# A change to a kernel

A Trainium2 kernel in Tile.

## The inputs

From the reference program:

~~~python
D_MODEL = 1024
BATCH = 1
SEQ = 512
DEPTH = 1
CHUNK = 64
GMLP_GROUPS = 8
GMLP_GROUP_DIM = 64
GMLP_WIDTH = GMLP_GROUPS * GMLP_GROUP_DIM
GMLP_BLOCK = 128
DIFF_HEADS = 8
DIFF_QK_DIM = 64
DIFF_V_DIM = 2 * DIFF_QK_DIM
DIFF_QK_WIDTH = DIFF_HEADS * 2 * DIFF_QK_DIM
DIFF_WIDTH = DIFF_HEADS * DIFF_V_DIM
Q_BLOCK = 128
N_GROUPS = 4
EXPERTS_PER_GROUP = 8
N_EXPERTS = N_GROUPS * EXPERTS_PER_GROUP
EXPERT_TOPK = 2
EXPERT_HIDDEN = 512
DISPATCH_BLOCK = 256
ALPHA = (2.0 * DEPTH) ** 0.25
BETA = (8.0 * DEPTH) ** -0.25
LN_EPS = 1e-5
RMS_EPS = 1e-5
OFF_U = 0
OFF_V = OFF_U + GMLP_WIDTH
OFF_Q = OFF_V + GMLP_WIDTH
OFF_K = OFF_Q + DIFF_QK_WIDTH
OFF_VAL = OFF_K + DIFF_QK_WIDTH
OFF_GA = OFF_VAL + DIFF_WIDTH
OFF_GB = OFF_GA + D_MODEL
IN_WIDTH = OFF_GB + D_MODEL
kernel_name = 'hybrid_gmlp_diffattn_hmoe_deepnorm'
~~~

The reference program's inputs, by name, type and shape:

~~~text
x: float32 [1, 512, 1024]
w_in: float32 [1, 1024, 6144]
b_in: float32 [1, 6144]
sg_ln_g: float32 [1, 512]
sg_ln_b: float32 [1, 512]
sg_w: float32 [1, 8, 128, 128]
sg_b: float32 [1, 8, 128]
w_branch_a: float32 [1, 512, 1024]
lam_q1: float32 [1, 64]
lam_k1: float32 [1, 64]
lam_q2: float32 [1, 64]
lam_k2: float32 [1, 64]
subln_g: float32 [1, 128]
w_branch_b: float32 [1, 1024, 1024]
w_out: float32 [1, 1024, 1024]
ln1_g: float32 [1, 1024]
ln1_b: float32 [1, 1024]
w_group: float32 [1, 1024, 4]
b_group: float32 [1, 4]
w_expert: float32 [1, 1024, 32]
b_expert: float32 [1, 32]
w_gate: float32 [1, 32, 1024, 512]
w_up: float32 [1, 32, 1024, 512]
w_down: float32 [1, 32, 512, 1024]
ln2_g: float32 [1, 1024]
ln2_b: float32 [1, 1024]
~~~

## The kernel

This version passes the check below. Parts that the changes do not touch are left out, as marked.

~~~python
import math
from contextlib import ExitStack
import concourse.bass as bass
import concourse.tile as tile
from concourse import mybir
from concourse.bass import ds
from concourse._compat import with_exitstack
F32 = mybir.dt.float32
F32R = mybir.dt.float32r
BF = mybir.dt.bfloat16
F16 = mybir.dt.float16
I32 = mybir.dt.int32
# ... lines 13 to 17 left out
T = 512
D = 1024
NT = 4
HEADS = 8
E = 32
FF = 512
# ... lines 24 to 31 left out
OFF_Q, OFF_K, OFF_VAL, OFF_GA, OFF_GB = 1024, 2048, 3072, 4096, 5120
# ... lines 33 to 35 left out
def hybrid_block(ctx: ExitStack, tc: tile.TileContext, x, w_in, b_in, sg_ln_g, sg_ln_b, sg_w, sg_b,
                 w_branch_a, lam_q1, lam_k1, lam_q2, lam_k2, subln_g, w_branch_b, w_out,
# ... lines 38 to 41 left out
    V, S, G, P = nc.vector, nc.scalar, nc.gpsimd, nc.tensor
    psum = ctx.enter_context(tc.tile_pool(name="psum", bufs=1, space=PS))
    def bank(tag):
        return psum.tile([128, 512], F32, name="ps_" + tag, tag=tag, bufs=4)
# ... lines 46 to 48 left out
    const = ctx.enter_context(tc.tile_pool(name="const", bufs=1, side="left"))
    ident = const.tile([128, 128], F32, name="ident")
    G.memset(ident, 0.0)
    G.affine_select(out=ident, in_=ident, pattern=[[-1, 128]], compare_op=OP.not_equal, fill=1.0,
                    base=0, channel_multiplier=1)
    eps_c = const.tile([128, 1], F32, name="eps_c")
    G.memset(eps_c, EPS)
    def bcast(pool, src, off, n, name, **kw):
        t = pool.tile([128, n], F32, name=name, **kw)
        G.dma_start(t, dram(src, off, [[0, 128], [1, n]]))
        return t
    RS = const.tile([128, NT, E], F32, name="RS")
    O1 = const.tile([128, NT, E], F32, name="O1")
# ... lines 62 to 64 left out
    big = mkpool(ctx, "big", "right")
    def slot(tag, dtype=F32, shape=(128, 4, 512)):
# ... lines 67 to 73 left out
        elif tag[0] == "S":
# ... lines 75 to 78 left out
    def split(src, hi, lo):
        S.copy(hi, src)
        V.tensor_sub(lo, src, hi.bitcast(F32))
    wcount = [0]
    def wunit(parts, nsplit=3):
        return wsplit(wload(parts), nsplit)
    def wload(parts):
        raw = big.tile([128, 2, 512], F32, name="wraw", tag="raw", bufs=2)
        c = 0
        for src, row0, ld, col0, n in parts:
            nc.sync.dma_start(raw[:, :, c:c + n], dram(src, row0 * ld + col0, [[ld, 128], [128 * ld, 2], [1, n]]))
            c += n
        return raw
    def wsplit(raw, nsplit=3):
        w = slot(f"W{wcount[0] % nsplit}", F32R, [128, 2] + list(raw.shape[1:]))
        wcount[0] += 1
        split(raw, w[:, 0], w[:, 1])
        return w[:, 0], w[:, 1]
    def mm3(o, lh, ll, rh, rl, first, last):
        P.matmul(o, lhsT=lh, rhs=rh, start=first, stop=False)
        P.matmul(o, lhsT=lh, rhs=rl, start=False, stop=False)
        P.matmul(o, lhsT=ll, rhs=rh, start=False, stop=last)
    for i in range(2):
        big.tile([128, 2, 512], F32, name="wraw", tag="raw", bufs=2)
    W_ = [slot(f"W{i}", F32R) for i in range(3)]
    X = [slot(f"X{i}", F32R) for i in range(4)]
    O = [slot(f"O{i}") for i in range(4)]
    xT = [(X[d // 2][:, 2 * (d % 2)], X[d // 2][:, 2 * (d % 2) + 1]) for d in range(8)]
    oT = []
# ... lines 108 to 111 left out
    def transpose_x(d, xs):
        pt = bank("w")
        for t in range(NT):
            P.transpose(pt[:, t * 128:(t + 1) * 128], xs[:, t], ident)
        split(pt, *xT[d])
# ... lines 117 to 127 left out
    G.iota(dist, pattern=[[-1, 512]], base=384, channel_multiplier=1, allow_small_or_imprecise_dtypes=True)
    S.activation(dist, dist, AF.Abs)
# ... lines 130 to 137 left out
    bcol = const.tile([128, 49], F32, name="bcol")
    sub8 = const.tile([128, 1], F32, name="sub8")
    def bias_columns():
        pb = bank("w")
        P.transpose(pb[:, :49], brow, ident[:49, :49])
        V.tensor_copy(bcol, pb[:, :49])
        V.tensor_scalar(sub8, bcol[:, 48:49], 1.0 - LAM_INIT, None, op0=OP.mult)
# ... lines 145 to 147 left out
    for i, src in enumerate((lam_q1, lam_k1, lam_q2, lam_k2)):
        G.dma_start(lq[:, i, :], dram(src, 0, [[0, 128], [1, 64]]))
    def lambda_value():
# ... lines 151 to 154 left out
        S.activation(lexp, lsum, AF.Exp)
        V.tensor_scalar(lam, lexp[:, 0:1], lexp[:, 1:2], LAM_INIT, op0=OP.subtract, op1=OP.add)
    unit_list = []
    for u in range(4):
        for k2 in range(4):
            unit_list.append([(w_in, k2 * 256, 6144, OFF_Q + u * 256, 256), (w_in, k2 * 256, 6144, OFF_K + u * 256, 256)])
        unit_list += [u * 8 + k4 for k4 in range(2)]
    for part in (1, 0):
        unit_list += [[(w_in, k2 * 256, 6144, part * 512, 512)] for k2 in range(4)]
    uraw, usplit = {}, {}
    def unit_load(i):
        if i >= len(unit_list) or i in uraw:
            return
        parts = unit_list[i]
        if isinstance(parts, int):
            u, k4 = divmod(parts, 8)
            uraw[i] = big.tile([128, 4, 256], F32, name="wraw", tag="raw", bufs=2)
            nc.sync.dma_start(uraw[i], dram(w_in, k4 * 512 * 6144 + OFF_VAL + u * 256,
                                            [[6144, 128], [128 * 6144, 4], [1, 256]]))
        else:
            uraw[i] = wload(parts)
    steps = []
    def later(n, *fs):
        while len(steps) < n:
            steps.append([])
        steps[n - 1] += fs
    def step():
        if steps:
            for f in steps.pop(0):
                f()
    def unit_hi(i):
        w = slot(f"W{wcount[0] % 3}", F32R, [128, 2] + list(uraw[i].shape[1:]))
        wcount[0] += 1
        S.copy(w[:, 0], uraw[i])
# ... lines 189 to 196 left out
    def project_qk(u):
        acc = [bank("acc") for _ in range(4)]
        xs = {}
        for k2 in range(4):
            i = 6 * u + k2
            if u == 0:
                if k2 == 0:
# ... lines 204 to 211 left out
                if k2 < 2:
                    xs.update({d: load_x(d) for d in range(2 * k2 + 4, 2 * k2 + 6)})
                if k2 < 3:
                    unit_load(k2 + 2)
                    for d in range(2 * k2 + 2, 2 * k2 + 4):
                        transpose_x(d, xs[d])
                if k2 == 2:
                    bias_columns()
            hi, lo = unit(i)
            for c in range(4):
                for kk in range(2):
                    k = 2 * k2 + kk
                    cs = slice(c * 128, (c + 1) * 128)
                    mm3(acc[c], hi[:, kk, cs], lo[:, kk, cs], xT[k][0], xT[k][1], k == 0, k == 7)
                if k2 == 3:
                    take_qk(u, c, acc[c])
                step()
    qk = {}
    def take_qk(u, c, ps):
# ... lines 231 to 235 left out
        hi = qp.tile([128, T], F32R, name="qh" if c < 2 else "kh", bufs=2)
        lo = qp.tile([128, T], F32R, name="ql", bufs=2) if c < 2 else kl
        b = bcol[:, 8 * (1 + c // 2) + h:8 * (1 + c // 2) + h + 1]
        S.activation(hi, ps, AF.Identity, bias=b)
        V.scalar_tensor_tensor(lo, ps, b, hi.bitcast(F32), op0=OP.add, op1=OP.subtract)
        if c < 2:
            moves = ((QS[0:64, 0], hi[0:64]), (QS[64:128, 0], lo[0:64]),
                     (QS[64:128, 1], hi[64:128]), (QS[0:64, 1], lo[64:128]))
        else:
            moves = ((K1[0:64, 0], hi[0:64]), (K1[64:128, 0], hi[0:64]),
                     (K1[0:64, 1], hi[64:128]), (K1[64:128, 1], hi[64:128]))
        for dst, src in moves:
            nc.sync.dma_start(dst.bitcast(F32), src.bitcast(F32))
    def project_v(u):
# ... lines 250 to 252 left out
        raw = [bank("acc") for _ in range(2)]
        for k4 in range(2):
            hi, lo = unit(6 * u + 4 + k4)
            for t in range(NT):
                ts = slice(t * 128, (t + 1) * 128)
                o = raw[t // 2][:, (t % 2) * 256:(t % 2) * 256 + 256]
                for kk in range(4):
                    k = 4 * k4 + kk
                    st = k == 0 and t % 2 == 0
                    P.matmul(o, lhsT=xT[k][0][:, ts], rhs=hi[:, kk], start=st, stop=False, skip_group_check=True)
                    P.matmul(o, lhsT=xT[k][0][:, ts], rhs=lo[:, kk], start=False, stop=False, skip_group_check=True)
                    P.matmul(o, lhsT=xT[k][1][:, ts], rhs=hi[:, kk], start=False, stop=k == 7, skip_group_check=True)
                if k4 == 1 and t % 2:
                    t2 = t // 2
                    vf = qp.tile([128, 2, 256], F32, name="vf", bufs=1)
                    V.tensor_tensor(vf, raw[t2].rearrange("p (t c) -> p t c", t=2),
                                    bv[:, None, :].to_broadcast([128, 2, 256]), op=OP.add)
                    later(1, lambda vf=vf, d=slice(2 * t2, 2 * t2 + 2): split(vf, vh[:, d], vl[:, d]))
# ... lines 271 to 273 left out
    def head_bias(h):
        if h < HEADS:
            biases[h] = ap.tile([128, 512], F32, name="bias", tag="bias")
            G.tensor_scalar(biases[h], dist, -8.0 * 2.0 ** -(h + 1), None, op0=OP.mult)
    o32 = []
    def head_steps(base, h, QS, K1, kl, vh, vl, at_once=False):
# ... lines 280 to 282 left out
        def scores(qt):
            nk = 128 * (qt + 1)
            nm = max(nk, 256)
            qs = slice(qt * 128, (qt + 1) * 128)
            sp = [bank("w"), bank("w")]
            for c in range(2):
                P.matmul(sp[c][:, :nm], lhsT=QS[:, c, qs], rhs=K1[:, c, :nm], start=True, stop=False)
                half = slice(c * 64, c * 64 + 64)
# ... lines 291 to 296 left out
        def exps(qt):
            for c in range(2):
                j = qt * 2 + c
                S.activation(ee[qt][c], ee[qt][c], AF.Exp, bias=small["nmx"][:, j:j + 1], scale=-1.0,
                             accum_out=small["sm"][:, j:j + 1])
        def weights(qt):
            j, ra = slice(qt * 2, qt * 2 + 2), small["ra"]
            V.reciprocal(ra[:, j], small["sm"][:, j])
            V.tensor_scalar(ra[:, qt * 2 + 1:qt * 2 + 2], ra[:, qt * 2 + 1:qt * 2 + 2], lam, -1.0, op0=OP.mult, op1=OP.mult)
        def scale(qt):
            ra = small["ra"]
            S.activation(ee[qt][1], ee[qt][1], AF.Copy, scale=ra[:, qt * 2 + 1:qt * 2 + 2])
# ... lines 309 to 311 left out
        def transposed(g):
            pt = bank("w")
# ... lines 314 to 317 left out
            for i, (qt, kt) in enumerate(blocks):
                P.transpose(pt[:, i * 128:(i + 1) * 128], ee[qt][0][:, kt * 128:(kt + 1) * 128], ident)
# ... lines 320 to 323 left out
        def values():
            small["po"] = po = bank("w")
            vs = slice((h % 2) * 128, (h % 2) * 128 + 128)
            plan = ((0, 0, 0, 512), (1, 1, 0, 384), (2, 2, 256, 256), (3, 2, 0, 256))
            for kt, g, c0, n in plan:
                for i, (l, r) in enumerate(((vh, 0), (vh, 1), (vl, 0))):
                    P.matmul(po[:, 512 - n:], lhsT=l[:, kt, vs], rhs=aT[g][r][:, c0:c0 + n],
                             start=kt == 0 and i == 0, stop=kt == 3 and i == 2)
        def finish_head():
            o32.append(O[2 + h // 4][:, h % 4])
            S.copy(o32[h], small["po"])
# ... lines 335 to 347 left out
        for i, qt in enumerate((3, 2, 1, 0)):
            plan += [(i + n, f(g, qt)) for n, g in ((4, differ), (3, scale), (2, weights), (1, exps))]
        for i, g in enumerate((2, 1, 0)):
# ... lines 351 to 354 left out
    def mean_squares(o32):
        pm = bank("w")
        for r in range(2):
            sq = [ap.tile([128, T], F32, name="sq", tag=tag) for tag in ("e30", "e31", "bias", "sq")]
            for c in range(4):
                S.activation(sq[c], o32[4 * r + c], AF.Square)
# ... lines 361 to 364 left out
    def sublayer_norm(o32, pm):
# ... lines 366 to 379 left out
        S.activation(rinv[:, 0], pm, AF.Sqrt, bias=eps_c)
        V.reciprocal(rinv[:, 0], rinv[:, 0])
        S.copy(rms, rinv[:, 0])
        S.activation(rinv[:, 1], rms.bitcast(F32), AF.Copy, scale=low[:, 0:1])
        V.scalar_tensor_tensor(rms, rinv[:, 0], low[:, 1:2], rinv[:, 1], op0=OP.mult, op1=OP.add)
        on = []
        for h in range(HEADS):
            pb = bank("w")
            P.matmul(pb, lhsT=hsel[:, h], rhs=rms, start=True, stop=True)
            on.append(gp.tile([128, T], F32, name="on", bufs=2))
            V.scalar_tensor_tensor(on[h], o32[h], sub8, pb, op0=OP.mult, op1=OP.mult)
            if h % 2:
                O[h // 2] = slot(f"O{h // 2}", F32R)
                for i in range(2):
                    oT.append((O[h // 2][:, 2 * i], O[h // 2][:, 2 * i + 1]))
                    split(on[h - 1 + i], *oT[-1])
    with tc.manual_schedule():
        head_bias(0)
        for u in range(4):
            project_qk(u)
            if u == 0:
                lambda_value()
            vh, vl = project_v(u)
            if u < 3:
                for j in range(2):
                    head_steps(12 * j, 2 * u + j, *qk.pop(2 * u + j), vh, vl)
            else:
                head_steps(0, 6, *qk.pop(6), vh, vl)
    def project_uv(part, dst, manual):
        if part == 0:
            ms.append(mean_squares(o32))
        acc = [bank("acc") for _ in range(NT)]
        buv = bcast(gp1, b_in, part * 512, 512, "buv")
        for k2 in range(4):
            hi, lo = unit(24 + 4 * (1 - part) + k2)
            for t in range(NT):
                ts = slice(t * 128, (t + 1) * 128)
                for kk in range(2):
                    k = 2 * k2 + kk
                    mm3(acc[t], xT[k][0][:, ts], xT[k][1][:, ts], hi[:, kk], lo[:, kk], k == 0, k == 7)
                step()
        for t in range(NT):
            V.tensor_tensor(dst[:, t], acc[t], buv, op=OP.add)
            S.activation(dst[:, t], dst[:, t], AF.Gelu)
    ms = []
    with tc.manual_schedule():
        project_uv(1, vv, True)
        while steps:
            step()
# ... lines 429 to 435 stand in the diff
    zT = [(Z[f // 2][:, 2 * (f % 2)], Z[f // 2][:, 2 * (f % 2) + 1]) for f in range(4)]
    slot("E0")
    gm = ExitStack()
    gp = mkpool(gm, "gp", "left")
    sublayer_norm(o32, pm)
    if "oT" in dbg:
        for h in range(HEADS):
            nc.sync.dma_start(dbg["oT"][h], oT[h][0].bitcast(F32))
            nc.sync.dma_start(dbg["oTl"][h], oT[h][1].bitcast(F32))
    sgg = bcast(gp, sg_ln_g, 0, 512, "sgg")
    sgb = bcast(gp, sg_ln_b, 0, 512, "sgb")
    bsr = gp.tile([8, 128], F32, name="bsr")
    G.dma_start(bsr, sg_b[0])
    pb = bank("w")
    P.transpose(pb[:, :8], bsr, ident[:8, :8])
    bs = gp.tile([128, 8], F32, name="bs")
    V.tensor_copy(bs, pb[:, :8])
    wsr = gp.tile([128, 8, 128], F32, name="wsr")
    nc.sync.dma_start(wsr, sg_w[0].rearrange("g t s -> t g s"))
    G.memset(wsr[0:64, :, 64:128], 0.0)
    wsT = []
    for g in range(2):
        pt = bank("w")
        for i in range(4):
            P.transpose(pt[:, i * 128:(i + 1) * 128], wsr[:, 4 * g + i, :], ident)
        th = gp.tile([128, 4, 128], F32R, name=f"wsh{g}")
        tl = gp.tile([128, 4, 128], F32R, name=f"wsl{g}")
        split(pt.rearrange("p (a b) -> p a b", a=4), th, tl)
        wsT.append((th, tl))
    vvh = gp.tile([128, NT, 512], F32R, name="vvh")
    vvl = gp.tile([128, NT, 512], F32R, name="vvl")
    def norm_stats(pool, src, nchunk, name):
        st = pool.tile([128, nchunk, 6], F32, name=name + "st", bufs=2)
        for i in range(nchunk):
            V.bn_stats(st[:, i], src[:, i * 512:(i + 1) * 512])
        return norm_finish(pool, st, name)
    def norm_finish(pool, st, name):
        mv = pool.tile([128, 2], F32, name=name + "mv", bufs=2)
        V.bn_aggr(mv, st)
        rstd = pool.tile([128, 1], F32, name=name + "rstd", bufs=2)
        S.activation(rstd, mv[:, 1:2], AF.Sqrt, bias=eps_c)
        V.reciprocal(rstd, rstd)
        return mv[:, 0:1], rstd
    for t in range(NT):
        mean, rstd = norm_stats(gp, vv[:, t], 1, "sg")
# ... lines 481 to 483 left out
    for g in range(8):
        pm = bank("w")
        gs = slice(g * 64, (g + 1) * 64)
        po = pm[:, :256].rearrange("p (n c) -> p n c", n=4)
        mm3(po, wsT[g // 4][0][:, g % 4], wsT[g // 4][1][:, g % 4], vvh[:, :, gs], vvl[:, :, gs], True, True)
        V.scalar_tensor_tensor(vv[:, :, gs], po, bs[:, g:g + 1], uu[:, :, gs], op0=OP.add, op1=OP.mult)
    for f in range(4):
        pt = bank("w")
        for t in range(NT):
            P.transpose(pt[:, t * 128:(t + 1) * 128], vv[:, t, f * 128:(f + 1) * 128], ident)
        split(pt, *zT[f])
    if "zT" in dbg:
        for f in range(4):
            nc.sync.dma_start(dbg["zT"][f], zT[f][0].bitcast(F32))
            nc.sync.dma_start(dbg["zTl"][f], zT[f][1].bitcast(F32))
# ... lines 499 to 504 left out
    S_ = [slot(f"S{i}", F32R) for i in range(4)]
# ... lines 506 to 512 left out
    rp1 = mkpool(p4, "rp1", "left")
    rz = mkpool(p4, "rz", "left")
    def big4(i, name, shape=(128, 2, T)):
        return (rp1 if i else rp0).tile(list(shape), F32, name=name, tag=f"t{i}")
    big4(0, "part")
    LA = rq.tile([128, NT, 40], F32, name="LA")
    M8 = rq.tile([128, NT, 2, 8], F32, name="M8")
    wb = rq.tile([128, NT, E], F32, name="wb")
    gx = rq.tile([128, NT, 8], F32, name="gx")
    gw = rq.tile([128, 3, NT], F32, name="gw")
    G.memset(LA, -BIG)
    ring = ["E0", "E1", "E2", "O0", "O1", "O2", "O3", "Z0", "Z1", "X0", "X1", "X2", "X3", "S0", "S1"]
    chunks = {}
    NP = E // 2
    order = [(p, c) for p in range(NP - 2) for c in range(12)]
    for cs in ((0, 8), (8, 10), (10, 12)):
        order += [(p, c) for p in (NP - 2, NP - 1) for c in range(*cs)]
    where = {pc: i for i, pc in enumerate(order)}
    def chunk_load(dst, i, kk):
        p, c = order[i]
        if c < 8:
            src = dram((w_gate, w_up)[c // 4], (2 * p * D + 256 * (c % 4) + 128 * kk) * FF,
                       [[FF, 128], [D * FF, 2], [1, FF]])
        elif p < NP - 1 or c < 10:
            src = dram(w_down, (2 * p * FF + 256 * (c % 2) + 128 * kk) * D + 512 * ((c - 8) // 2),
                       [[D, 128], [FF * D, 2], [1, 512]])
        else:
            for j in range(2):
                nc.sync.dma_start(dst[:, j].rearrange("p (k c) -> p k c", k=4),
                                  dram(w_down, (2 * p + j) * FF * D + 512 + 256 * (c - 10) + 128 * kk,
                                       [[D, 128], [128 * D, 4], [1, 128]]))
            return
        nc.sync.dma_start(dst, src)
    held = {}
    def halves(tag):
        if tag not in held:
            if tag == "raw":
                held[tag] = [big.tile([128, 2, 512], F32, name="craw", tag="raw", bufs=2) for _ in range(2)]
            else:
                c = slot(tag, F32, (128, 2, 2, 512))
                held[tag] = [c[:, kk] for kk in range(2)]
        return held[tag]
    def load_chunks(i0, i1):
        for i in range(i0, min(i1, 12 * (E // 2))):
            if i not in chunks:
                chunks[i] = halves(ring[i % len(ring)])
                for kk in range(2):
# ... lines 560 to 583 stand in the diff
    G.iota(eid, pattern=[[1, E]], base=0, channel_multiplier=0, allow_small_or_imprecise_dtypes=True)
    grp = const.tile([128, E], F32, name="grp")
    G.iota(grp.rearrange("p (g e) -> p g e", g=4), pattern=[[1, 4], [0, 8]], base=0, channel_multiplier=0,
           allow_small_or_imprecise_dtypes=True)
    io1 = const.tile([128, CAP], F32, name="io1")
    G.iota(io1, pattern=[[1, CAP]], base=1, channel_multiplier=0, allow_small_or_imprecise_dtypes=True)
    ones_b = const.tile([128, 128], BF, name="ones_b")
    G.memset(ones_b, 1.0)
    tri = const.tile([128, 128], BF, name="tri")
    G.affine_select(out=tri, in_=ones_b, pattern=[[1, 128]], compare_op=OP.is_gt, fill=0.0, base=0,
                    channel_multiplier=-1)
    sel = const.tile([128, NT, E], BF, name="sel")
    identb = const.tile([128, 128], F16, name="identb")
    V.tensor_copy(identb, ident)
    aux = const.tile([128, NT, E // 2, 8], F16, name="aux")
    for t in range(NT):
        G.memset(aux[:, t, :, 1], float(128 * t))
    G.iota(aux[:, :, :, 0], pattern=[[0, NT], [0, E // 2]], base=1, channel_multiplier=1,
           allow_small_or_imprecise_dtypes=True)
    wr = rz.tile([128, 8, 100], F32, name="wr")
    G.memset(wr, 0.0)
    nc.sync.dma_start(wr[:, :, 32:36], dram(w_group, 0, [[4, 128], [512, 8], [1, 4]]))
    nc.sync.dma_start(wr[:, :, 0:32], dram(w_expert, 0, [[32, 128], [128 * 32, 8], [1, 32]]))
    tmp = big4(2, "tmp")[:, 0]
    gbr, ones_f, br = tmp[0:16, 0:128], tmp[:, 128:256], tmp[:, 256:292]
    G.dma_start(gbr[0:8], dram(ln1_g, 0, [[128, 8], [1, 128]]))
# ... lines 610 to 656 stand in the diff
    lg = [lgb0[:, 0], mv.tile([128, 512], F32, name="lg1", tag="ohT")]
    lb = [lgb0[:, 1], mv.tile([128, 512], F32, name="lb1", tag="tok1")]
    for n in range(2):
        for v, src in ((lg[n], ln1_g), (lb[n], ln1_b)):
# ... lines 661 to 679 stand in the diff
            mm3(acc[t], sT[k][0][:, ts], sT[k][1][:, ts], hi[:, kk], lo[:, kk], k == 0, k == 7)
    def residual(acc, n, t):
        hn = h[t][:, n * 512:(n + 1) * 512]
        V.scalar_tensor_tensor(hn, hn, ALPHA, acc[t], op0=OP.mult, op1=OP.add)
    def stats(n, t):
        V.bn_stats(st1[t][:, n], h[t][:, n * 512:(n + 1) * 512])
    def transposes(n, t):
        pt = bank("acc")
        for i in range(4):
            P.transpose(pt[:, i * 128:(i + 1) * 128], h[t][:, n * 512 + i * 128:n * 512 + (i + 1) * 128], ident)
        if t % 2 == 0:
            hTs[n, t // 2] = big4(2 if n else 1 - t // 2, "hT", (128, 2, 4, 128))
        hT = hTs[n, t // 2][:, t % 2]
        S.copy(hT, pt.rearrange("p (a b) -> p a b", a=4))
        return hT
    def norm_scalars(pool, st, name):
        mv = pool.tile([128, 2], F32, name=name + "mv", bufs=2)
        V.bn_aggr(mv, st)
        rstd = pool.tile([128, 1], F32, name=name + "rstd", bufs=2)
        S.activation(rstd, mv[:, 1:2], AF.Sqrt, bias=eps_c)
        V.reciprocal(rstd, rstd)
        nb = pool.tile([128, 1], F32, name=name + "nb", bufs=2)
        V.tensor_scalar(nb, mv[:, 0:1], rstd, -1.0, op0=OP.mult, op1=OP.mult)
        return rstd, nb
    def logits_mm(t, hT1):
        pl = bank("acc")
        for d in range(8):
            src = hT0[t] if d < 4 else hT1
            P.matmul(pl[:, :36], lhsT=src[:, d % 4], rhs=wr[:, d, 0:36], start=d == 0, stop=d == 7)
        return pl
    def choose(t, pl, rstd, u):
        L, m8, o1 = LA[:, t], M8[:, t], O1[:, t]
        V.scalar_tensor_tensor(L[:, :36], pl[:, :36], rstd, u, op0=OP.mult, op1=OP.add)
        if "L" in dbg:
            nc.sync.dma_start(dbg["L"][t], L[:, :36])
        i8 = rq.tile([128, 2, 8], U32, name="i8", bufs=2)
        M = rq.tile([128, E], F32, name="M", bufs=2)
        V.max(out=m8[:, 0], in_=L[:, 32:40])
        V.max_index(out=i8[:, 0], in_max=m8[:, 0], in_values=L[:, 32:40])
        V.tensor_scalar(M, grp, i8[:, 0, 0:1], -BIG, op0=OP.not_equal, op1=OP.mult)
        V.tensor_add(M, M, L[:, 0:32])
        V.max(out=m8[:, 1], in_=M)
        V.max_index(out=i8[:, 1], in_max=m8[:, 1], in_values=M)
        V.tensor_scalar(o1, eid, i8[:, 1, 0:1], None, op0=OP.is_equal)
        V.scalar_tensor_tensor(sel[:, t], eid, i8[:, 1, 1:2], o1, op0=OP.is_equal, op1=OP.add)
    def rank_mm(t):
        pr = bank("acc")
# ... lines 727 to 734 left out
    def evacuate(pg, first=False):
        shape = (128, 8, 128)
        xe = big4(0, "xe", shape) if first else mv.tile(list(shape), F32, name="xe", tag="xh")
        for d in range(8):
            src = pg[d // 4][:, (d % 4) * 128:(d % 4 + 1) * 128]
            g, b = gbc[:, 0 if first else 1, d:d + 1], gbc[:, 2, d:d + 1]
            if d < 4:
                S.activation(xe[:, d], src, AF.Identity, bias=b, scale=g)
            else:
                V.tensor_scalar(xe[:, d], src, g, b, op0=OP.mult, op1=OP.add)
        return xe
    def gather0_mm(pg, t):
        for d in range(8):
            P.matmul(pg[d // 4][:, (d % 4) * 128:(d % 4 + 1) * 128], lhsT=h[t][:, d * 128:(d + 1) * 128],
                     rhs=oh0[:, t], start=d % 4 == 0 and t == 0, stop=t == NT - 1,
                     skip_group_check=True)
    def gate_exps():
        V.tensor_tensor(gx[:, :, 0:4], LA[:, :, 32:36], M8[:, :, 0, 0:1].to_broadcast([128, NT, 4]), op=OP.subtract)
        V.tensor_sub(gx[:, :, 4:5], M8[:, :, 1, 1:2], M8[:, :, 1, 0:1])
        S.activation(gx[:, :, 0:5], gx[:, :, 0:5], AF.Exp)
        S.activation(warm, eps_c, AF.Silu)
    def gate_weights():
        gs, w1, w2 = [gw[:, i] for i in range(3)]
        V.tensor_reduce(gs, gx[:, :, 0:4], axis=AX, op=OP.add)
        ex = gx[:, :, 4]
        V.scalar_tensor_tensor(w1, ex, 1.0, gs, op0=OP.add, op1=OP.mult)
        V.reciprocal(w1, w1)
        V.tensor_mul(w2, w1, ex)
        V.tensor_sub(wb, sel, O1)
        V.tensor_mul(wb, wb, w2[:, :, None].to_broadcast([128, NT, E]))
        V.tensor_mul(O1, O1, w1[:, :, None].to_broadcast([128, NT, E]))
        V.tensor_add(Wm, O1, wb)
        flat = lambda v: v.rearrange("p t e -> p (t e)")
        ax = aux.rearrange("p t q j -> p (t q) j")[:, :, 2:8].rearrange("p q (e j) -> p q e j", j=3)
        wv, rv = [flat(v).rearrange("p (q e) -> p q e", e=2) for v in (Wm, wb)]
        V.tensor_scalar(ax[:, :, :, 0], wv, WSCALE, None, op0=OP.mult)
        V.scalar_tensor_tensor(rv, wv, WSCALE, ax[:, :, :, 0], op0=OP.mult, op1=OP.subtract)
        V.tensor_copy(ax[:, :, :, 1], rv)
        V.tensor_sub(ax[:, :, :, 2], rv, ax[:, :, :, 1])
    def norm1(t):
        rstd, nb = norm_scalars(rq, st1[t], "l1")
        u = rq.tile([128, 36], F32, name="u", bufs=2)
# ... lines 777 to 803 stand in the diff
        load_chunks(13, 17)
        ready, hT1, pl = {}, {}, {}
        def half1(t):
            hT1[t] = transposes(1, t)
            ready[t] = norm1(t)
        def rank_of(t):
            rank(t, rank_mm(t))
        for t in range(NT):
            out_proj(acc1, 6, t)
            if t >= 1:
                half1(t - 1)
            out_proj(acc1, 7, t)
            if t >= 1:
                pl[t - 1] = logits_mm(t - 1, hT1[t - 1])
            residual(acc1, 1, t)
            stats(1, t)
            if t >= 1:
                if t == 2:
                    oh0 = rq.tile([128, NT, CAP * 2], F32, name="oh0")
                if t >= 2:
                    rank_of(t - 2)
                choose(t - 1, pl[t - 1], *ready[t - 1])
        load_chunks(17, 19)
        t = NT - 1
        pg = [bank("w"), bank("w")]
        half1(t)
        gather0_mm(pg, 0)
        pl[t] = logits_mm(t, hT1[t])
        rank_of(t - 1)
        choose(t, pl[t], *ready[t])
        gather0_mm(pg, 1)
        gather0_mm(pg, 2)
        rank_of(t)
        gather0_mm(pg, 3)
        xe = evacuate(pg, True)
        gate_exps()
    def gate_up(p, xe, filler=None):
        pg, pu = bank("acc"), bank("acc")
        for o, base in ((pg, 0), (pu, 4)):
            for k in range(8):
                if filler and base and k % 2:
# ... lines 845 to 849 left out
        if p:
            done = where[p, 7] + 1
            load_chunks(done - 8 + AHEAD, done + AHEAD)
        return pg, pu
    with tc.manual_schedule():
        gu = gate_up(0, xe)
        gate_weights()
    ring += ["E4", "E3"]
    AHEAD = len(ring)
# ... lines 859 to 863 left out
    HS = [sTp.tile([128, 4, D], F16, name=f"hs{i}", tag=f"S{2 + i}") for i in range(2)]
# ... lines 865 to 870 left out
    def split_h(t):
        hs[t] = [HS[t // 2][:, 2 * (t % 2) + j] for j in range(2)]
        S.activation(hs[t][0], h[t], AF.Copy, scale=HSCALE)
        V.scalar_tensor_tensor(hs[t][1], h[t], HSCALE, hs[t][0], op0=OP.mult, op1=OP.subtract)
    def scale_h(eng, t, n):
        cs = slice(n * 512, (n + 1) * 512)
        eng.tensor_mul(y[t][:, cs], h[t][:, cs], lg[n])
        eng.tensor_add(y[t][:, cs], y[t][:, cs], lb[n])
# ... lines 879 to 890 left out
    def slot_info(p, ohf, tag="w"):
        pi = bank(tag)
# ... lines 893 to 902 left out
        V.tensor_scalar(ohT, tok1, tid, None, op0=OP.is_equal)
        return ohT
    def glu(pg, pu, scale=1.0 / WSCALE):
        sl = mw.tile([128, FF], F32, name="sl", tag="olo")
        S.activation(sl, pg, AF.Silu)
        V.scalar_tensor_tensor(sl, sl, scale, pu, op0=OP.mult, op1=OP.mult)
        return sl
    def glu_transpose(sl, tag="w", hT=None):
        pt = bank(tag)
        for f in range(4):
            P.transpose(pt[:, f * 128:(f + 1) * 128], sl[:, f * 128:(f + 1) * 128], ident)
        if hT is None:
            hT = mv.tile([128, 4, 128], F32, name="hT", tag="xh")
        S.copy(hT, pt.rearrange("p (a b) -> p a b", a=4))
        return hT
    def down_mm(p, n, hT, ks=range(4), po=None):
        if po is None:
            po = bank("acc")
# ... lines 921 to 926 left out
    def down(p, n, hT, ws):
# ... lines 928 to 930 left out
        S.activation(oh, po, AF.Copy, scale=ws)
        V.scalar_tensor_tensor(ol, po, ws, oh.bitcast(F32), op0=OP.mult, op1=OP.subtract)
        return oh, ol
    def combine(p, n, ohT, oh, ol):
        pcs = [bank("w") for _ in range(NT)]
        for i, o in enumerate((oh, ol)):
# ... lines 937 to 941 left out
    def overflow():
        mx = nc.values_load(cnti[0:1, E:E + 1], min_val=0, max_val=T)
        with tc.If(mx > CAP):
# ... lines 945 to 948 left out
            with tc.For_i(0, E, 1) as e:
                V.tensor_scalar(ecur, ecur, -1.0, None, op0=OP.add)
                ce = nc.values_load(cnti[0:1, ds(e, 1)], min_val=0, max_val=T)
                with tc.If(ce > CAP):
                    for t in range(NT):
# ... lines 954 to 956 left out
                        pgu = [bank("acc"), bank("acc")]
                        for d2 in range(2):
                            hx = mw.tile([128, 4, 128], F32, name="hx", tag="ohi")
                            pt = bank("w")
# ... lines 961 to 969 left out
                            for i in range(4):
                                k = 4 * d2 + i
                                for src, o in ((w_gate, pgu[0]), (w_up, pgu[1])):
                                    for c in range(2):
                                        cs = slice(c * 256, (c + 1) * 256)
                                        w = mw.tile([128, 1, 256], F32, name="ow")
                                        G.dma_start(w, src[0][ds(e, 1), k * 128:(k + 1) * 128, cs]
                                                    .rearrange("o p f -> p o f"))
                                        P.matmul(o[:, cs], lhsT=hx[:, i], rhs=w[:, 0],
                                                 start=k == 0 and c == 0, stop=k == 7, skip_group_check=True)
                        aT = glu_transpose(glu(*pgu, 1.0), hT=mv.tile([128, 4, 128], F32, name="aT", tag="ohT"))
                        for n in range(2):
                            po = bank("acc")
                            for k in range(4):
                                for c in range(2):
                                    cs = slice(n * 512 + c * 256, n * 512 + (c + 1) * 256)
                                    w = mw.tile([128, 1, 256], F32, name="ow")
                                    G.dma_start(w, w_down[0][ds(e, 1), k * 128:(k + 1) * 128, cs]
# ... lines 988 to 994 left out
    def counts():
        pn = bank("w")
# ... lines 997 to 1001 left out
    def ln2_params():
        l2 = halves(ring[12 * (E // 2) % len(ring)])
        for i, src in enumerate((ln2_g, ln2_b)):
            nc.sync.dma_start(l2[i], dram(src, 0, [[0, 128], [512, 2], [1, 512]]))
        return l2
    def y_banks():
        pc = [bank("w") for _ in range(NT)]
        return pc, lambda t: P.matmul(pc[t], lhsT=ident, rhs=y[t][:, 512:], start=True, stop=False,
                                      skip_group_check=True)
    def pair(p, gu, ohf, nxt):
        tid, ws = slot_info(p, ohf)
        sl = glu(*gu)
        pg = [bank("acc"), bank("acc")]
# ... lines 1015 to 1022 left out
        load_chunks(12 * p + 8 + AHEAD, 12 * (p + 1) + AHEAD)
# ... lines 1024 to 1032 left out
    def last_pairs(gu, ohf, nxt):
        pp = (NP - 2, NP - 1)
        l2 = ln2_params()
        spare = [ring[(12 * NP + i) % len(ring)] for i in range(1, 5)]
        for tag in spare:
            held.pop(tag, None)
# ... lines 1039 to 1054 left out
        def split_out(p, n, po, cs):
            oh, ol = [v[:, cs] for v in ov[p, n]]
            S.activation(oh, po[:, cs], AF.Copy, scale=ws[p])
            V.scalar_tensor_tensor(ol, po[:, cs], ws[p], oh.bitcast(F32), op0=OP.mult, op1=OP.subtract)
        pg = [bank("acc"), bank("acc")]
        expand(pp[0], gu, ohf, "w", lambda: gather_mm(pg, nxt, 0, 8))
        xe = evacuate(pg)
        pc, preload = y_banks()
        gu = gate_up(pp[1], xe, preload)
        S.activation(warm2, eps_c, AF.Silu)
        expand(pp[1], gu, nxt, "acc")
        S.activation(warm2, eps_c, AF.Sqrt)
        full = slice(0, 512)
        p0 = {}
        def combine0(ps, ts, ending):
            for t in ts:
                if t not in p0:
                    p0[t] = bank("acc")
            for p in ps:
# ... lines 1074 to 1080 left out
        def combine1(p, cs, stop=False):
            for h in range(2):
                for t in range(NT):
                    P.matmul(pc[t][:, cs], lhsT=ohT[p][:, t * 128:(t + 1) * 128], rhs=ov[p, 1][h][:, cs],
                             start=False, stop=stop and h == 1, skip_group_check=True)
        def columns(po, m):
            p = pp[1]
            cs = slice(m * 128, (m + 1) * 128)
            for k in range(4):
                for j in range(2):
                    P.matmul(po[j * 64:(j + 1) * 64, cs], lhsT=hT[p][:, k, j * 64:(j + 1) * 64],
# ... lines 1092 to 1104 left out
        most, rest = slice(0, 256), slice(256, 512)
        po = [bank("acc"), bank("acc")]
# ... lines 1107 to 1115 left out
        finish(l2, pc)
    def finish(l2, pc):
        mv2 = mw.tile([128, NT, 2], F32, name="mv2")
        sc = mw.tile([128, NT, 2], F32, name="sc")
        z = slot(ring[(12 * NP + 5) % len(ring)])
        diag = slot(ring[(12 * NP + 6) % len(ring)], F32, (128, 16, 128))
        pz = [bank("acc") for _ in range(NT)]
        def shift(t):
            P.matmul(pz[t], lhsT=ident, rhs=l2[1][:, 1], start=True, stop=False, skip_group_check=True)
        def aggregate(t):
            V.bn_aggr(mv2[:, t], st2[t])
            S.activation(sc[:, t, 0:1], mv2[:, t, 1:2], AF.Sqrt, bias=eps_c)
        def scaled(t):
            V.scalar_tensor_tensor(z[:, t], pc[t], mv2[:, t, 0:1], l2[0][:, 1], op0=OP.subtract, op1=OP.mult)
        def offset(t):
            V.tensor_scalar(sc[:, t, 1:2], mv2[:, t, 0:1], sc[:, t, 0:1], -1.0, op0=OP.mult, op1=OP.mult)
        def normal(t):
            yn = y[t][:, 0:512]
            S.activation(yn, yn, AF.Identity, bias=sc[:, t, 1:2], scale=sc[:, t, 0:1])
        def affine(eng, t, cs=slice(0, 512)):
            yn = y[t][:, cs]
            eng.tensor_mul(yn, yn, l2[0][:, 0, cs])
            eng.tensor_add(yn, yn, l2[1][:, 0, cs])
        def first(t):
            yn = y[t][:, 0:512]
            nc.sync.dma_start(out[0, t * 128:(t + 1) * 128, 0:512], yn)
        def second(t):
            P.matmul(pz[t], lhsT=diag[:, t], rhs=z[:, t], start=False, stop=True, skip_group_check=True)
            S.copy(y[t][:, 512:], pz[t])
            nc.sync.dma_start(out[0, t * 128:(t + 1) * 128, 512:], y[t][:, 512:])
        shift(0)
        for t in range(NT):
            V.bn_stats(st2[t][:, 1], pc[t])
# ... lines 1149 to 1157 left out
            S.activation(diag[:, t], ident, AF.Copy, scale=sc[:, t, 0:1])
            if t == 0:
                normal(0)
                affine(G, 0)
                first(0)
# ... lines 1163 to 1166 left out
            if t == 2:
                affine(G, 1)
                first(1)
        a, b = slice(0, 256), slice(256, 512)
# ... lines 1171 to 1176 left out
        first(3)
        first(2)
    with tc.manual_schedule():
        load_chunks(0, AHEAD + 8)
# ... lines 1181 to 1189 left out
        G.iota(tok1, pattern=[[1, T]], base=1, channel_multiplier=0, allow_small_or_imprecise_dtypes=True)
# ... lines 1191 to 1196 left out
    with tc.manual_schedule():
# ... lines 1198 to 1201 left out
_INS = ['x', 'w_in', 'b_in', 'sg_ln_g', 'sg_ln_b', 'sg_w', 'sg_b', 'w_branch_a', 'lam_q1', 'lam_k1', 'lam_q2',
        'lam_k2', 'subln_g', 'w_branch_b', 'w_out', 'ln1_g', 'ln1_b', 'w_group', 'b_group', 'w_expert', 'b_expert',
        'w_gate', 'w_up', 'w_down', 'ln2_g', 'ln2_b']
_OUTS = [((1, 512, 1024), 'float32')]
def kernel(**inputs):
# ... lines 1207 to 1211 left out
    for name in _INS:
        a = _np.ascontiguousarray(inputs[name])
        arrays[f"in_{name}_dram"] = a
        args.append(nc.dram_tensor(f"in_{name}_dram", a.shape, mybir.dt.from_np(a.dtype), kind="ExternalInput").ap())
    for i, (shape, dtype) in enumerate(_OUTS):
        dt = mybir.dt.from_np(_np.dtype(dtype))
        args.append(nc.dram_tensor(f"out_{i}_dram", shape, dt, kind="ExternalOutput").ap())
# ... lines 1219 to 1221 left out
    got = tuple(r.results[0][f"out_{i}_dram"] for i in range(len(_OUTS)))
    return got[0]
~~~

## The check

Each version is built for the chip and then run in the instruction-level simulator with its race detector on. The run must end, and the outputs must be finite and agree with the reference within bounds. A version can fail by a data race, a semaphore race, a deadlock, NaN or inf, wrong values, a read of memory that it has not written, or a refusal by the build. The simulator fills memory that was never written with NaN and refuses most reads of bytes that still belong to an earlier tile. Tile gives a tile its slot at its first write; tiles of one tag take their slots in the order in which the code first writes them, while other ready work may be reordered; a deadlock over slots is found when the kernel is built. The race detector takes semaphore waits and drains, with what follows from them, as order. Queue order serves between TensorE's matmuls and transposes, except in the row-tile case below; on another engine it does not order a compute instruction's write after an earlier compute instruction's read, whatever the distance. It also counts as data races, when nothing orders them, two engines on one PSUM bank and 32-partition quadrant, reads included; two matmuls from different row tiles of one tiling mode into one bank and quadrant; and two Pool instructions in which different Q7 cores both read or both write the same 16 partitions, the cores being counted from each operand's start partition. Most reads of SBUF or PSUM bytes last written under another tensor's name are refused, padding included.

## Change 1, to the kernel above

~~~diff
--- before.py
+++ after.py
@@ -429,7 +429,7 @@
     head_steps(0, 7, *qk.pop(7), vh, vl, True)
     project_uv(0, uu, False)
     pm = ms[0]
-    gate_units = [wunit([(w_in, k2 * 256, 6144, OFF_GB, 512)]) for k2 in range(2)]
+    gate_units = [wunit([(w_in, k2 * 256, 6144, OFF_GB, 512)]) for k2 in range(3)]
     att.close()
     late = mkpool(ctx, "late", "right")
     Z = [slot(f"Z{i}", F32R) for i in range(2)]
@@ -560,24 +560,34 @@
                     chunk_load(chunks[i][kk], i, kk)
     def chunk(p, r, j, k):
         return chunks[where[p, r + k // 2]][k % 2][:, j]
-    stream = [None]
-    def load_unit(parts):
-        raw = wload(parts)
-        if stream[0] is not None:
-            if 9 <= stream[0] < 19:
-                load_chunks(stream[0] - 6, stream[0] - 5)
-            stream[0] += 1
-        return raw
-    def fm_product(src, ld, col0, kt, rhs, tag, units=()):
-        acc = [bank(tag) for _ in range(4)]
-        for k2 in range(kt // 2):
-            hi, lo = units[k2] if k2 < len(units) else wsplit(load_unit([(src, k2 * 256, ld, col0, 512)]))
-            for c in range(4):
-                cs = slice(c * 128, (c + 1) * 128)
-                for kk in range(2):
-                    k = 2 * k2 + kk
-                    mm3(acc[c], hi[:, kk, cs], lo[:, kk, cs], rhs[k][0], rhs[k][1], k == 0, k == kt - 1)
-        return acc
+    front = [(w_in, k2 * 256, 6144, OFF_GB, 512) for k2 in range(3, 4)]
+    for n in range(2):
+        if n:
+            front += [(w_in, k2 * 256, 6144, OFF_GB + 512, 512) for k2 in range(4)]
+        front += [(w_branch_b, k2 * 256, 1024, n * 512, 512) for k2 in range(4)]
+        front += [(w_branch_a, k2 * 256, 1024, n * 512, 512) for k2 in range(2)]
+        front += [(w_in, k2 * 256, 6144, OFF_GA + n * 512, 512) for k2 in range(4)]
+    w_out0 = len(front)
+    front += [(w_out, (v % 4) * 256, 1024, (v // 4) * 512, 512) for v in range(8)]
+    raws, units = {}, {}
+    def front_load(i):
+        if i < len(front):
+            raws[i] = wload([front[i]])
+            c = i - w_out0 + 8
+            if 3 <= c < 13:
+                load_chunks(c, c + 1)
+    def front_split(i):
+        if i < len(front):
+            v = i - w_out0
+            if v >= 5:
+                ring.append(f"W{wcount[0] % 3}")
+            if v == 7:
+                ring.insert(-2, "raw")
+            units[i] = wsplit(raws.pop(i))
+    def front_unit(i):
+        front_split(i + 2)
+        front_load(i + 4)
+        return units[i]
     desc = const.tile([128, 32], F32, name="desc")
     G.iota(desc, pattern=[[-1, 32]], base=32, channel_multiplier=0, allow_small_or_imprecise_dtypes=True)
     eid = const.tile([128, E], F32, name="eid")
@@ -610,47 +620,76 @@
     G.dma_start(gbr[8:16], dram(ln1_b, 0, [[128, 8], [1, 128]]))
     G.dma_start(br[:, 32:36], dram(b_group, 0, [[0, 128], [1, 4]]))
     G.dma_start(br[:, 0:32], dram(b_expert, 0, [[0, 128], [1, 32]]))
+    G.memset(ones_f, 1.0)
     rs_, rc_ = rq.tile([128, 36], F32, name="rs"), rq.tile([128, 36], F32, name="rc")
     gbc = const.tile([128, 3, 8], F32, name="gbc")
     def fold_router():
-        pgb = bank("acc")
+        pgb = bank("w")
         P.transpose(pgb[:, :16], gbr, ident[:16, :16])
         V.tensor_copy(gbc[:, 0], pgb[:, 0:8])
         V.tensor_scalar(gbc[:, 1], gbc[:, 0], 1.0 / HSCALE, None, op0=OP.mult)
         V.tensor_copy(gbc[:, 2], pgb[:, 8:16])
         V.tensor_tensor(wr[:, :, 64:100], wr[:, :, 0:36], gbc[:, 2, :, None].to_broadcast([128, 8, 36]), op=OP.mult)
         V.tensor_tensor(wr[:, :, 0:36], wr[:, :, 0:36], gbc[:, 0, :, None].to_broadcast([128, 8, 36]), op=OP.mult)
-        G.memset(ones_f, 1.0)
-        psc = bank("acc")
+    def router_sums():
+        psc = bank("w")
         for d in range(8):
             P.matmul(psc[:, :100], lhsT=ones_f, rhs=wr[:, d], start=d == 0, stop=d == 7)
         V.tensor_copy(rs_, psc[:, 0:36])
         V.tensor_add(rc_, psc[:, 64:100], br)
-    for n in range(2):
-        if n == 1:
-            stream[0] = 0
-            load_chunks(0, 3)
-            for t in range(NT):
-                nc.sync.dma_start(h[t], x[0, t * 128:(t + 1) * 128, :])
+    def fm_product(us, rhs, tag, done=None, between={}):
+        acc = [bank(tag) for _ in range(4)]
+        for k2, u in enumerate(us):
+            hi, lo = u if isinstance(u, tuple) else front_unit(u)
+            for c in range(4):
+                cs = slice(c * 128, (c + 1) * 128)
+                for kk in range(2):
+                    k = 2 * k2 + kk
+                    mm3(acc[c], hi[:, kk, cs], lo[:, kk, cs], rhs[k][0], rhs[k][1], k == 0, k == len(rhs) - 1)
+                if k2 == len(us) - 1 and done:
+                    done(c, acc[c])
+                if (k2, c) in between:
+                    between[k2, c]()
+        return acc
+    def branches(n, between):
         part = [big4(c, f"part{c}") for c in range(2)]
         pc = [part[c // 2][:, c % 2] for c in range(4)]
-        gate = fm_product(w_in, 6144, OFF_GB + n * 512, 8, xT, "acc", () if n else gate_units)
-        for c in range(4):
-            S.activation(pc[c], gate[c], AF.Sigmoid, bias=bcol[:, 40 + 4 * n + c:41 + 4 * n + c])
-        prod = fm_product(w_branch_b, 1024, n * 512, 8, oT, "w")
-        for c in range(4):
-            V.tensor_mul(pc[c], pc[c], prod[c])
-        if n == 0:
-            fold_router()
-        prod = fm_product(w_branch_a, 1024, n * 512, 4, zT, "acc")
-        gate = fm_product(w_in, 6144, OFF_GA + n * 512, 8, xT, "w")
+        at = 11 * n
+        def gate_b(c, ps):
+            S.activation(pc[c], ps, AF.Sigmoid, bias=bcol[:, 40 + 4 * n + c:41 + 4 * n + c])
+        def branch_b(c, ps):
+            V.tensor_mul(pc[c], pc[c], ps)
+        fm_product(range(at, at + 4) if n else gate_units + [units[0]], xT, "acc", gate_b)
+        at += 4 if n else 1
+        yield
+        fm_product(range(at, at + 4), oT, "w", branch_b)
+        prod = fm_product(range(at + 4, at + 6), zT, "acc", None, between)
         sgt = big4(2, "sg")
-        for c in range(4):
+        def gate_a(c, ps):
             sg = sgt[:, c % 2]
-            S.activation(sg, gate[c], AF.Sigmoid, bias=bcol[:, 32 + 4 * n + c:33 + 4 * n + c])
+            S.activation(sg, ps, AF.Sigmoid, bias=bcol[:, 32 + 4 * n + c:33 + 4 * n + c])
             V.tensor_mul(sg, sg, prod[c])
             V.tensor_add(pc[c], pc[c], sg)
             split(pc[c], *sT[4 * n + c])
+        fm_product(range(at + 6, at + 10), xT, "w", gate_a)
+    front_load(0)
+    front_split(0)
+    front_load(1)
+    front_load(2)
+    first = branches(0, {(0, 1): fold_router, (1, 1): router_sums})
+    next(first)
+    front_split(1)
+    front_load(3)
+    front_split(2)
+    front_load(4)
+    with tc.manual_schedule():
+        for _ in first:
+            pass
+        load_chunks(0, 3)
+        for t in range(NT):
+            nc.sync.dma_start(h[t], x[0, t * 128:(t + 1) * 128, :])
+        for _ in branches(1, {}):
+            pass
     st1 = [rq.tile([128, 2, 6], F32, name=f"st1{t}") for t in range(NT)]
     warm = const.tile([128, 1], F32, name="warm")
     lgb0 = mv.tile([128, 2, 512], F32, name="lgb0", tag="xh")
@@ -661,19 +700,8 @@
             G.dma_start(v, dram(src, n * 512, [[0, 128], [1, 512]]))
             G.tensor_scalar(v, v, ALPHA, None, op0=OP.mult)
     hT0, hTs = {}, {}
-    raws, units = {}, {}
-    def w_out_load(v):
-        if v < 8:
-            raws[v] = load_unit([(w_out, (v % 4) * 256, 1024, (v // 4) * 512, 512)])
-    def w_out_split(v):
-        if v < 8:
-            if v >= 5:
-                ring.append(f"W{wcount[0] % 3}")
-            if v == 7:
-                ring.insert(-2, "raw")
-            units[v] = wsplit(raws.pop(v))
     def out_proj(acc, v, t):
-        hi, lo = units[v]
+        hi, lo = units[w_out0 + v]
         ts = slice(t * 128, (t + 1) * 128)
         for kk in range(2):
             k = 2 * (v % 4) + kk
@@ -777,27 +805,20 @@
         V.scalar_tensor_tensor(u, rs_, nb, rc_, op0=OP.mult, op1=OP.add)
         S.activation(h[t], h[t], AF.Identity, bias=nb, scale=rstd)
         return rstd, u
-    for v in range(2):
-        w_out_load(v)
-    w_out_split(0)
-    w_out_load(2)
-    w_out_split(1)
-    w_out_load(3)
     with tc.manual_schedule():
         S.activation(warm, eps_c, AF.Sqrt)
         acc0 = [bank("acc") for _ in range(NT)]
         for v in range(4):
-            w_out_split(v + 2)
-            w_out_load(v + 4)
+            front_unit(w_out0 + v)
             for t in range(NT):
                 out_proj(acc0, v, t)
         acc1 = [bank("w") for _ in range(NT)]
-        w_out_split(6)
+        front_split(w_out0 + 6)
         for t in range(NT):
             out_proj(acc1, 4, t)
             residual(acc0, 0, t)
             stats(0, t)
-        w_out_split(7)
+        front_split(w_out0 + 7)
         for t in range(NT):
             out_proj(acc1, 5, t)
             hT0[t] = transposes(0, t)
~~~

### Trace

1. Hunks in diff order.
 - `gate_units`: three W units instead of two (tags W0 to W2, `raw`).
 - `load_unit`, `stream` and the old `fm_product` become `front`, `front_load`, `front_split` and `front_unit`: raw, W and ring tags, chunk indices.
 - `fold_router` splits in two: banks move from "acc" to "w", and the `ones_f` memset moves earlier.
 - `fm_product` gains `done` and `between`; the loop over n becomes a generator `branches`, mostly under `manual_schedule`, with a prologue.
 - `w_out_load` and `w_out_split` go; `out_proj` reads `units[w_out0 + v]`, and the last phase calls `front_unit` and `front_split`.

2. Index table. `front` starts with one GB unit (k2=3). For n=0 come 4 of branch_b, 2 of branch_a and 4 of GA: indices 1-4, 5-6, 7-10. For n=1: GB 11-14, branch_b 15-18, branch_a 19-20, GA 21-24. So `w_out0` = 25 and the list ends at 33. In `branches`, n=0 starts at 0, adds 1, then uses `range(1, 5)`, `range(5, 7)`, `range(7, 11)`. For n=1 `at` = 11, then 15, with ranges 15-18, 19-20, 21-24. Every consumer matches its weights. `k == len(rhs) - 1` gives 7 for xT and oT and 3 for zT, which two units cover.

3. Raw slots, `bufs=2`. Prologue: load 0, split 0, load 1, load 2 (takes raw 0's slot, after split 0), split 1, load 3, split 2, load 4. Left outstanding: 3 and 4. `front_unit(1)`: split 3, load 5. `front_unit(12)`: split 14, load 16. `front_unit(28)`: split 30, load 32. Each load follows the split that frees its slot, and DMA order on the sync queue matches use.

4. W slots inside the manual part, three tags in rotation. `front_unit(i)` splits i+2 into the tag of unit i-1, whose matmuls the code has already written. At i=1, unit 3 takes the tag of unit 0, read by the GB product before the `yield`. At i=25, unit 27 takes that of unit 24, read by the last GA product. Splits 31 and 32 take the tags of 28 and 29: split 31 comes after the acc0 loop, and split 32 follows `out_proj(acc1, 4, t)`, which read unit 29. No queue waits on something behind itself.

5. The prologue is different. Does `front_split(0)` deadlock? Three gate units occupy all three W tags, so unit 0 is the fourth split and reuses the tag of `gate_units[0]`. Its `S.copy` stands in the code before `next(first)` emits the matmuls that read `gate_units[0]`. In a manual region this order would put a wait ahead of its cause in code order. Here `front_load(0)` through the first `front_load(4)` stand outside `tc.manual_schedule()`, as does the GB product up to the `yield`. There other ready work may be reordered. The k2=0 matmuls need only xT, `gate_units[0]` and "acc" banks, the latter evacuated in `project_uv` by `V.tensor_tensor(dst[:, t], acc[t], buv, ...)`. None depends on split 0. They run, the W slot is released, split 0 follows, then load 2, then the k2=3 matmuls. Write order within the tag stays code order: gate unit 0, then unit 0. Splits 1 and 2 stand after the product that reads gate units 1 and 2. The cycle does not form.

6. Chunk prefetches on sync in manual code. `c = i - w_out0 + 8`, so c=3 is i=20, issued by `front_unit(16)`. Ring[3] is "O0", holding oT 0 and 1, read by unit 15: already coded. c=4 (O1) comes at `front_unit(17)`, after unit 16 reads oT 2,3. c=6 (O3) at 19, after unit 18. c=7 (Z0) at 20, after unit 19 reads zT 0,1. c=8 (Z1) at 21, after 20. c=9 (X0) at 22, after 21 reads xT 0,1. c=11 (X2) at 24, after 23. c=12 (X3) at `front_unit(25)`, after 24. Every slot's last reader precedes its DMA in code by exactly one unit, so the sync queue cannot block behind a matmul that needs a later load. c=13 is refused by `< 13`, and `load_chunks(13, 17)` takes over. The old counter gave `stream - 6` with w_out unit v at 14+v, that is, chunk 8+v: the same number.

7. Ring edits. `v >= 5` appends at splits 30, 31 and 32, and v=7 inserts "raw" at -2, as the removed function did. No chunk is indexed between v=5 and v=7, because c=12 was issued earlier with 15 entries. The tag name follows `wcount` before the split increments it, so a changed phase of `wcount` renames tags consistently.

8. Banks. branch_b holds four "w" banks until `V.tensor_mul(pc[c], pc[c], ps)`. `fold_router` at (0, 1) takes "w" while branch_a accumulates in "acc"; its V copies read it out. `router_sums` at (1, 1) takes the next "w". The GA product then takes four "w" tiles, waiting only for reads already queued. Groups open in "acc" are untouched by writes to "w" banks, and the Trainium skill's PSUM page keeps zero regions within a bank. `done(c, acc[c])` reads bank c while TensorE writes other banks, so no collision arises.

9. `tmp` under tag t2: `gbr`, `br` and `ones_f` are columns 0:128, 256:292 and 128:256. The memset is now automatic, before any reader, and its write covers all 128 partitions of what `router_sums` loads. `sgt = big4(2, "sg")` is first written in `gate_a`, after `router_sums` has read `br` and `ones_f`. `rs_` and `rc_` are written before `norm1` reads them.

10. `part` tiles for n=1 retake t0 and t1. Their first write is `gate_b`'s Sigmoid; the last old readers are the splits to `sT[c]` in n=0's `gate_a`, earlier in code. `S` waits on V, V on PE, and nothing points back.

11. `load_chunks(0, 3)` and the h loads follow the n=0 branches under manual order. The pools for h and E stand in left-out lines; nothing printed shows them sharing a tag with an operand of n=1.

12. Python names: the generator body runs at `next(first)`, after `units[0]` exists; `isinstance(u, tuple)` matches what `wsplit` returns. `first` inside `finish` is local there. No new operand form appears, so legality is unchanged.

13. Forecast: no printed line yields a fault. The riskiest access is split 0's write into the slot of `gate_units[0]` ahead of its readers; what closes it is that the k2=0 matmuls, which read it, do not depend on split 0. Residual doubt lies in the unseen pool layout of step 11. The version is expected to pass.

Verdict before the run: it passes the check (chance of passing: 79 in 100).

### Result

The version passed the check.

## Why change 1 passed

A near version deadlocked:

~~~text
DeadlockException: Deadlock detected!
Tile sX0_3709 (needed by I-3710, InstDMACopy from kernel.py::545) is waiting for a slot of tag 'X0' of pool 'big' (bufs=1); all of that tag's slots are held by sX0_82.
Tile sX1_3717 (needed by I-3718, InstDMACopy from kernel.py::545) is waiting for a slot of tag 'X1' of pool 'big' (bufs=1); all of that tag's slots are held by sX1_83.
Tile sX2_3725 (needed by I-3726, InstDMACopy from kernel.py::545) is waiting for a slot of tag 'X2' of pool 'big' (bufs=1); all of that tag's slots are held by sX2_84.
[cut]
~~~

From that version to this one (the hunks that bear on the fault; 3 others are left out):

~~~diff
--- before.py
+++ after.py
@@ -611,8 +621,9 @@
     G.dma_start(br[:, 32:36], dram(b_group, 0, [[0, 128], [1, 4]]))
     G.dma_start(br[:, 0:32], dram(b_expert, 0, [[0, 128], [1, 32]]))
+    G.memset(ones_f, 1.0)
     rs_, rc_ = rq.tile([128, 36], F32, name="rs"), rq.tile([128, 36], F32, name="rc")
     gbc = const.tile([128, 3, 8], F32, name="gbc")
     def fold_router():
-        pgb = bank("acc")
+        pgb = bank("w")
         P.transpose(pgb[:, :16], gbr, ident[:16, :16])
         V.tensor_copy(gbc[:, 0], pgb[:, 0:8])
@@ -621,35 +632,63 @@
         V.tensor_tensor(wr[:, :, 64:100], wr[:, :, 0:36], gbc[:, 2, :, None].to_broadcast([128, 8, 36]), op=OP.mult)
         V.tensor_tensor(wr[:, :, 0:36], wr[:, :, 0:36], gbc[:, 0, :, None].to_broadcast([128, 8, 36]), op=OP.mult)
-        G.memset(ones_f, 1.0)
-        psc = bank("acc")
+    def router_sums():
+        psc = bank("w")
         for d in range(8):
             P.matmul(psc[:, :100], lhsT=ones_f, rhs=wr[:, d], start=d == 0, stop=d == 7)
         V.tensor_copy(rs_, psc[:, 0:36])
         V.tensor_add(rc_, psc[:, 64:100], br)
-    for n in range(2):
-        if n == 1:
-            stream[0] = 0
-            load_chunks(0, 3)
-            for t in range(NT):
-                nc.sync.dma_start(h[t], x[0, t * 128:(t + 1) * 128, :])
+    def fm_product(us, rhs, tag, done=None, between={}):
+        acc = [bank(tag) for _ in range(4)]
+        for k2, u in enumerate(us):
+            hi, lo = u if isinstance(u, tuple) else front_unit(u)
+            for c in range(4):
+                cs = slice(c * 128, (c + 1) * 128)
+                for kk in range(2):
+                    k = 2 * k2 + kk
+                    mm3(acc[c], hi[:, kk, cs], lo[:, kk, cs], rhs[k][0], rhs[k][1], k == 0, k == len(rhs) - 1)
+                if k2 == len(us) - 1 and done:
+                    done(c, acc[c])
+                if (k2, c) in between:
+                    between[k2, c]()
+        return acc
+    def branches(n, between):
         part = [big4(c, f"part{c}") for c in range(2)]
         pc = [part[c // 2][:, c % 2] for c in range(4)]
-        gate = fm_product(w_in, 6144, OFF_GB + n * 512, 8, xT, "acc", () if n else gate_units)
-        for c in range(4):
-            S.activation(pc[c], gate[c], AF.Sigmoid, bias=bcol[:, 40 + 4 * n + c:41 + 4 * n + c])
-        prod = fm_product(w_branch_b, 1024, n * 512, 8, oT, "w")
-        for c in range(4):
-            V.tensor_mul(pc[c], pc[c], prod[c])
-        prod = fm_product(w_branch_a, 1024, n * 512, 4, zT, "acc")
-        gate = fm_product(w_in, 6144, OFF_GA + n * 512, 8, xT, "w")
+        at = 11 * n
+        def gate_b(c, ps):
+            S.activation(pc[c], ps, AF.Sigmoid, bias=bcol[:, 40 + 4 * n + c:41 + 4 * n + c])
+        def branch_b(c, ps):
+            V.tensor_mul(pc[c], pc[c], ps)
+        fm_product(range(at, at + 4) if n else gate_units + [units[0]], xT, "acc", gate_b)
+        at += 4 if n else 1
+        yield
+        fm_product(range(at, at + 4), oT, "w", branch_b)
+        prod = fm_product(range(at + 4, at + 6), zT, "acc", None, between)
         sgt = big4(2, "sg")
-        for c in range(4):
+        def gate_a(c, ps):
             sg = sgt[:, c % 2]
-            S.activation(sg, gate[c], AF.Sigmoid, bias=bcol[:, 32 + 4 * n + c:33 + 4 * n + c])
+            S.activation(sg, ps, AF.Sigmoid, bias=bcol[:, 32 + 4 * n + c:33 + 4 * n + c])
             V.tensor_mul(sg, sg, prod[c])
             V.tensor_add(pc[c], pc[c], sg)
             split(pc[c], *sT[4 * n + c])
-        if n == 0:
-            fold_router()
+        fm_product(range(at + 6, at + 10), xT, "w", gate_a)
+    front_load(0)
+    front_split(0)
+    front_load(1)
+    front_load(2)
+    first = branches(0, {(0, 1): fold_router, (1, 1): router_sums})
+    next(first)
+    front_split(1)
+    front_load(3)
+    front_split(2)
+    front_load(4)
+    with tc.manual_schedule():
+        for _ in first:
+            pass
+        load_chunks(0, 3)
+        for t in range(NT):
+            nc.sync.dma_start(h[t], x[0, t * 128:(t + 1) * 128, :])
+        for _ in branches(1, {}):
+            pass
     st1 = [rq.tile([128, 2, 6], F32, name=f"st1{t}") for t in range(NT)]
     warm = const.tile([128, 1], F32, name="warm")
~~~

The easiest place to break is `fold_router` against the slots of tag t2. `tmp = big4(2, "tmp")` holds `gbr`, `br` and `ones_f`, and `sgt = big4(2, "sg")` wants the same tag.

In the near version `fold_router()` stood after the `gate_a` work of n=0 and took `bank("acc")`, behind the four "acc" banks of `prod`. Those banks are freed by `V.tensor_mul(sg, sg, prod[c])`. That needs `sg`, which needs `tmp` released, which needs `fold_router`, which needs an "acc" bank: a cycle. The original kernel called `fold_router()` before `prod` was allocated.

Here `between[k2, c]()` runs both router halves at (0, 1) and (1, 1), before the first write of `sgt`. `bank("w")` is needed too: "w" is freed by `branch_b`, while "acc" is held by `prod` until `sg` exists. The same place with "acc" would close the cycle again (not run).

The message names X0, X1 and X2, held by the `xT` tiles. They are likely downstream: the n=1 products that read `xT` never get scheduled. The list is cut and does not show t2. The one-slot depth of t2 rests on left-out pool lines. The deciding rule, from the check, is that same-tag tiles are first written in code order; slot release comes from the Tile rules.

On a chip. No chip run of this version is shown, and a pass in the simulator leaves that open.

The trace in hindsight. The forecast was right. Steps 8 and 9 decided it: `fold_router` and `router_sums` take "w" banks that `branch_b` frees, and `sgt` is first written after `router_sums` has read `br` and `ones_f`. The trace did not join the two into the bank and t2 cycle that the near version met, and it named split 0 as the riskiest access. The index, raw, W and chunk counts in steps 2 to 7 recount correctly. Step 11 rested on left-out pool lines; the pass settles that doubt for the build and simulator, and step 5's too.

To carry over. When a helper that frees a shared-tag tile is moved past other work, check both its slot and its PSUM bank: if the bank's holders can only be released through the next tile of that tag, the build deadlocks, and the tiles named in the message may lie far downstream.
